# A change to a kernel

A Trainium2 kernel in raw Bass. Each change is traced through the code before it is run; then its result is given, and at the end why.

## The inputs

From the reference program:

~~~python
D_MODEL = 1024
BATCH = 1
SEQ = 256
DEPTH = 2
HEAD_DIM = 64
ATT_HEADS = D_MODEL // HEAD_DIM
ATT_WIDTH = ATT_HEADS * HEAD_DIM
ROT_DIM = HEAD_DIM // 4
ROPE_THETA = 500000.0
DILATED_PATTERNS = ((128, 1), (512, 4), (2048, 16))
MAX_REACH = 2048
Q_BLOCK = 128
SSM_WIDTH = D_MODEL // 2
SSM_GROUP = 16
SSM_GROUPS = SSM_WIDTH // SSM_GROUP
SSM_STATE = 64
POOL_WIDTH = 2 * D_MODEL
POOL_WINDOWS = (2, 4, 8, 16)
POOL_GROUP = POOL_WIDTH // len(POOL_WINDOWS)
EVEN_IN = 4 * ATT_WIDTH + 2 * SSM_WIDTH
EVEN_OUT = ATT_WIDTH + SSM_WIDTH
ODD_IN = 2 * POOL_WIDTH
N_EVEN = (DEPTH + 1) // 2
N_ODD = DEPTH // 2
RMS_EPS = 1e-6
RET_HEAD_DIM = 128
RET_WIDTH = D_MODEL // 2
RET_HEADS = RET_WIDTH // RET_HEAD_DIM
HGRN_HEAD_DIM = 128
HGRN_WIDTH = D_MODEL - RET_WIDTH
HGRN_HEADS = HGRN_WIDTH // HGRN_HEAD_DIM
MIX_WIDTH = RET_WIDTH + HGRN_WIDTH
IN_WIDTHS = [RET_WIDTH] * 4 + [HGRN_WIDTH] * 5
IN_COLS = sum(IN_WIDTHS)
RET_CHUNK = 128
HGRN_CHUNK = 64
ROPE_BASE = 10000.0
def setup_inputs(seed=0):
    out = dict(first_inputs(seed))
    for name, value in second_inputs(seed + 1).items():
        if name != "x":
            out[name + "_2"] = value
    return out
def setup_inputs(seed=0):
    import zlib
    import numpy as np
    out = dict(_drawn_inputs(seed))
    spreads = {}
    factors = {'ssm_a_re': 8.0,
     'ssm_glu_b': 5.917,
     'norm1_g_2': 2.822,
     'ret_norm_g_2': 6.363,
     'hgrn_norm_g_2': 6.573,
     'lower_bounds_2': 8.0,
     'norm2_g_2': 4.292,
     'final_norm_g_2': 2.832}
    for name, (base, spread) in spreads.items():
        noise = np.random.default_rng([zlib.crc32(name.encode()), seed]).standard_normal(out[name].shape)
        drawn = base * np.exp(spread * noise) if base else spread * noise
        out[name] = __import__('jax').numpy.asarray(drawn.astype(out[name].dtype))
    for name, factor in factors.items():
        out[name] = (out[name] * factor).astype(out[name].dtype)
    return out
~~~

## The kernel

This version passes the check below. Parts that the changes do not touch are left out, as marked.

~~~python
from contextlib import ExitStack
import math
import numpy as np
import concourse.bass as bass
from concourse import mybir
F32 = mybir.dt.float32
F32R = mybir.dt.float32r
U8 = mybir.dt.uint8
ALU = mybir.AluOpType
ACT = mybir.ActivationFunctionType
X = mybir.AxisListType.X
P = 128
S = 256
D = 1024
NT = S // P
DC = D // P
HEADS, HD = 16, 64
ROT = HD // 4
SSM_W, SSM_G, SSM_H, SSM_N = 512, 32, 16, 64
SSM_TILES = SSM_G * SSM_N // P
SL = 4
SB = S // SL
WINDOWS = (2, 4, 8, 16)
POOL_W = 2048
RH, RD = 4, 128
LEVELS = 8
NE, CAP, FF = 16, 32, 1024
EPS = 1e-6
RING = 6
# ... lines 30 to 52 left out
def constants():
# ... lines 54 to 58 left out
    mult = (d <= 128).astype(float) + ((d % 4 == 0) & (d <= 512)) + ((d % 16 == 0) & (d <= 2048))
# ... lines 60 to 76 left out
    put("slots", np.broadcast_to(np.arange(1, CAP + 1), (P, CAP)))
# ... lines 78 to 87 left out
    masks = np.zeros((P, LEVELS, P), np.float32)
    masks[:, 0] = a == b
    for l in range(1, LEVELS):
# ... lines 91 to 98 stand in the diff
        self.eng, self.sem, self.n = eng, sem, 0
    def go(self, ins):
        self.n += 1
        ins.then_inc(self.sem, 1)
    def settle(self):
        self.eng.wait_ge(self.sem, self.n)
    def link(self, ins):
        self.go(ins)
        self.settle()
def build(nc, a, out):
    with ExitStack() as ctx:
        def sb(name, shape, dt=F32):
            return ctx.enter_context(nc.sbuf_tensor(name, shape, dt))
        def sem(name):
            return ctx.enter_context(nc.semaphore(name))
        WORK = 17920
        shared = [("ring", [P, RING, SLOT]), ("xs", [P, NT, D]), ("xT", [P, DC, S]), ("work", [P, WORK])]
        with ExitStack() as names:
            ring, xs, xT, work = [names.enter_context(nc.sbuf_tensor(n, shape, F32)) for n, shape in shared]
        ring_r, xs_r, xT_r, work_r = [sb(n + "_parts", shape, F32R) for n, shape in shared]
# ... lines 119 to 125 left out
        DP = [ctx.enter_context(nc.psum_tensor(f"dense{i}", [P, 2, 512], F32)) for i in range(2)]
        WB = [ctx.enter_context(nc.psum_tensor(f"bank{i}", [P, 512], F32)) for i in range(4)]
# ... lines 128 to 133 left out
        ident = cn("ident")
        def area(at, pattern, **sizes):
            n = 1
            for v in sizes.values():
                n *= v
# ... lines 139 to 150 stand in the diff
        bpow = [area(B_AT + 2048 * f, "p (t n) -> p t n", t=SSM_TILES, n=P) for f in range(2)]
        cpow = [area(C_AT + 2048 * f, "p (t n) -> p t n", t=SSM_TILES, n=P) for f in range(2)]
        cs = area(6144, "p (f n) -> p f n", f=2, n=SSM_TILES * SB)
        u_steps = area(8192, "p (c i b) -> p c i b", c=4, i=SL, b=SB)
        u_blocks = area(9216, "p (t b) -> p t b", t=SSM_TILES, b=SB)
# ... lines 156 to 160 left out
        skip = sb("skip", [P, SSM_TILES])
        bmat = xs[:, 0, :].rearrange("p (t f m) -> p t f m", f=2, t=SSM_TILES)
        cmat = xs[:, 1, :].rearrange("p (f t m) -> p f t m", f=2, t=SSM_TILES)
        within = [xs[:, 1, P * t:P * t + P] for t in range(8)] + [area(16896 + P * t, "p (n) -> p n", n=P) for t in range(8)]
# ... lines 165 to 167 left out
        by_re = area(16896, "p (f t m) -> p f t m", f=2, t=SSM_TILES, m=32)
        by_im = row[:].rearrange("p (f t m) -> p f t m", f=2, t=SSM_TILES)
        steps = row[:].rearrange("p (t b) -> p t b", t=SSM_TILES)
        eps = sb("eps", [P, 1])
        warm = sb("warm", [P, 1])
        yg = uT
        sg = area(16896, "p (c s) -> p c s", c=4, s=S)
        esc = [area(14336 + 384 * b, "p (k n) -> p k n", k=3, n=P) for b in range(2)]
        escT = [area(15104 + 384 * b, "p (k n) -> p k n", k=3, n=P) for b in range(2)]
        nmax = area(15872, "p (h i) -> p h i", h=HEADS, i=NT)
# ... lines 178 to 187 stand in the diff
        gT = area(4096, "p (c s) -> p c s", c=16, s=S)
        poolm = area(12288, "p (w n) -> p w n", w=4, n=3 * P)
        part = lambda at: work_r[:, at:at + 4096].rearrange("p (c s) -> p c s", c=16)
        mix_hi, mix_lo = part(8192), part(13824)
        g_hi, g_lo = part(0), part(4096)
        x_lo = xs_r[:].rearrange("p i (c s) -> p c i s", c=DC)
# ... lines 194 to 199 left out
        x_lo2 = work_r[:, 4096:6144].rearrange("p (c i s) -> p c i s", c=DC, i=NT)
# ... lines 201 to 241 left out
        units = []
# ... lines 243 to 251 left out
        for n in range(8):
            units.append(by_columns(a["odd_w_in"][0], D, 512 * n, 512))
        for g in range(4):
            units.append(by_columns(a["pool_w"][0][g], 512, 0, 512))
        for k in range(4):
            units.append(by_rows(a["odd_w_out"][0], 4 * k, 4))
        FIRST2, OUT2, MOE = [], [], []
        for l in range(2):
            FIRST2.append(len(units))
            for lo in (3584, 2048, 2560, 3072, 0, 512, 1024, 4096, 1536):
                units.append(by_columns(a["w_in_2"][l], D, lo, 512))
            OUT2.append(len(units))
            for k in (1, 0):
                units.append(by_rows(a["w_out_2"][l], 4 * k, 4))
            MOE.append(len(units))
            units += [None] * (6 * NE)
# ... lines 268 to 294 stand in the diff
        def slot_mem(s):
            return ring[:, s, :] if s < RING else work[:, EXTRA_AT + (s - RING) * SLOT:EXTRA_AT + (s - RING + 1) * SLOT]
        hi_done = sem("hi_done")
        lo_done = sem("lo_done")
        pool_hi_done = sem("pool_hi_done")
        mix_lo_done = sem("mix_lo_done")
        g_hi_done = sem("g_hi_done")
# ... lines 302 to 307 stand in the diff
        bmat_in = sem("bmat_in")
        cmat_in = sem("cmat_in")
        pool_in = sem("pool_in")
# ... lines 311 to 317 left out
        xT_ready = sem("xT_ready")
# ... lines 319 to 321 left out
        pv_done = sem("pv_done")
# ... lines 323 to 330 left out
        skip_in = sem("skip_in")
# ... lines 332 to 335 left out
        within_ps = sem("within_ps")
        within_sb = sem("within_sb")
        drive_ps = sem("drive_ps")
# ... lines 339 to 343 left out
        yg_ready = sem("yg_ready")
# ... lines 345 to 354 left out
        o_sb = sem("o_sb")
# ... lines 356 to 408 left out
        def _(sp):
            sp.dma_start(x[:], a["x"][0].rearrange("(i p) n -> p i n", p=P)).then_inc(x_in, 16)
            sp.dma_start(vec[:], a["vectors"]).then_inc(small_in, 16)
            sp.dma_start(con[:], a["constants"]).then_inc(small_in, 16)
# ... lines 413 to 421 stand in the diff
                for u in range(FIRST2[l], MOE[l]):
                    load(u)
                halves = [a[n][l].rearrange("e (p k) n -> e p k n", k=DC) for n in ("w_gate_2", "w_up_2")]
                down = a["w_down_2"][l].rearrange("e (q p b) n -> e p q b n", p=P, b=2)
                def load_moe(e, j, turn=None):
                    u = MOE[l] + j
                    s = slot_no[u]
                    if turn is not None:
                        sp.wait_ge(unit_done, turn * (6 * TURN_E) + (u - WHEEL + 1))
                    elif j >= WHEEL:
                        sp.wait_ge(unit_done, u - WHEEL + 1)
                    elif s >= RING:
                        sp.wait_ge(gm_sb, 4 * (l + 1))
                    else:
                        sp.wait_ge(unit_done, free_at(place[u]))
                    j = j % 6
                    if j < 4:
                        src = halves[j % 2][bass.ds(e, 1), :, 4 * (j // 2):4 * (j // 2) + 4, :]
                        src, dst = src.rearrange("o p k n -> (o p) k n"), slot_mem(s).rearrange("p (k n) -> p k n", k=4)
                    else:
                        src = down[bass.ds(e, 1), :, 2 * (j - 4):2 * (j - 4) + 2, :, :]
                        src = src.rearrange("o p q b n -> (o p) q (b n)")
                        dst = slot_mem(s).rearrange("p (q n) -> p q n", q=2)
                    sp.dma_start(dst, src).then_inc(landed[s], 16)
                for j in range(6 * TURN_E):
                    load_moe(j // 6, j)
                with sp.Fori(1, NE // TURN_E) as turn:
                    for j in range(6 * TURN_E):
                        load_moe(turn * TURN_E + j // 6, j, turn)
                for j in range(6 * TURN_E * (NE // TURN_E), 6 * NE):
                    load_moe(j // 6, j)
            sp.wait_ge(final_done, NT)
            sp.dma_start(out.rearrange("(i p) n -> p i n", p=P), xs[:]).then_inc(out_sent, 16)
            sp.wait_ge(out_sent, 16)
        @block.gpsimd
        def _(gp):
            own = Chain(gp, pool_own)
            g = nc.gpsimd
            gp.wait_ge(x_in, 16)
            gp.dma_start(b_rows, a["ssm_b"].rearrange("p (c f n) -> p c f n", c=4, f=2)).then_inc(bmat_in, 16)
            lo, hi = VEC["ssm_d"]
            for i in range(SL):
                gp.dma_start(skip[32 * i:32 * i + 32, :].rearrange("p (j c) -> p j c", j=4),
# ... lines 465 to 470 stand in the diff
                angle = cs[:, :, 4 * SB * c:4 * SB * (c + 1)]
                own.link(g.tensor_tensor(angle[:, 1, :].rearrange("p (t b) -> p t b", t=4),
                                         cn("block_start").unsqueeze(1).to_broadcast([P, 4, SB]),
                                         small[:, 0, 4 * c:4 * c + 4].unsqueeze(2).to_broadcast([P, 4, SB]), ALU.mult))
                own.link(g.tensor_tensor(angle[:, 0, :], angle[:, 1, :], cn("quarter").to_broadcast([P, 4 * SB]), ALU.add))
                own.link(g.tensor_tensor(whole, angle, cn("round").unsqueeze(1).to_broadcast([P, 2, 4 * SB]), ALU.add))
                own.link(g.tensor_tensor(whole, whole, cn("unround").unsqueeze(1).to_broadcast([P, 2, 4 * SB]), ALU.add))
                g.tensor_tensor(angle, angle, whole, ALU.subtract).then_inc(frac_ready, 1)
                gp.wait_ge(frac_ready, c + 1)
            for w, t in enumerate((q_tok, k_tok)):
                gp.wait_ge(dense_out, 3 + 2 * w)
                hv = t.rearrange("p i (h c) -> p i h c", c=HD)
                for i in range(NT):
                    x1, x2 = hv[:, i, :, 0:8], hv[:, i, :, 8:16]
                    cc = cn("rope_c").rearrange("p (i c) -> p i c", i=NT)[:, i:i + 1, :].to_broadcast([P, HEADS, 8])
                    ss = cn("rope_s").rearrange("p (i c) -> p i c", i=NT)[:, i:i + 1, :].to_broadcast([P, HEADS, 8])
# ... lines 487 to 491 left out
                    g.tensor_tensor(x1, t4[0], t4[1], ALU.subtract).then_inc(rope_done, 1)
                    g.tensor_tensor(x2, t4[2], t4[3], ALU.add).then_inc(rope_done, 1)
                    gp.wait_ge(rope_done, 4 * w + 2 * i + 2)
            def high_part(u):
# ... lines 496 to 504 stand in the diff
            g.tensor_tensor(gs_lo, gsT, gs_hi.bitcast(F32), ALU.subtract).then_inc(gs_lo_done, 1)
            high_part(11)
            high_part(12)
            gp.wait_ge(pv_done, HEADS)
            gp.dma_start(poolm, a["pool_mat"].rearrange("p (w n) -> p w n", w=4)).then_inc(pool_in, 16)
            gp.wait_ge(x_ready, 2)
            gp.dma_start(row[:], a["post_norm"][1:2, :].partition_broadcast(P)).then_inc(row_in, 16)
            gp.wait_ge(x_ready, 4)
            n_rot = 0
            for l in range(2):
                for w, t in enumerate((rq_tok, rk_tok)):
                    gp.wait_ge(dense_out, 26 + 11 * l + 7 + w)
                    hv = t.rearrange("p i (h c) -> p i h c", c=RD)
                    for i in range(NT):
                        x1, x2 = hv[:, i, :, 0:64], hv[:, i, :, 64:128]
                        cc = cn("rot_c").rearrange("p (i c) -> p i c", i=NT)[:, i:i + 1, :].to_broadcast([P, RH, 64])
# ... lines 521 to 526 left out
                        g.tensor_tensor(x1, t4[0], t4[1], ALU.subtract).then_inc(rot_done, 1)
                        g.tensor_tensor(x2, t4[2], t4[3], ALU.add).then_inc(rot_done, 1)
                        n_rot += 2
                        gp.wait_ge(rot_done, n_rot)
                gp.wait_ge(sel_ready, l + 1)
                with gp.Fori(0, NE) as e:
                    gp.wait_ge(csel_sb, e + (NE * l + 1))
                    gp.wait_ge(gt_ps, e + ((NE + 1) * l + 1))
# ... lines 535 to 538 left out
            gp.wait_ge(rot_done, n_rot)
            gp.dma_start(row[:], a["final_norm_g_2"].rearrange("(o n) -> o n", o=1).partition_broadcast(P)).then_inc(row_in, 16)
        @block.scalar
        def _(act):
# ... lines 543 to 550 left out
            def rms(i, src):
                own.link(s.activation(xs[:, i, :], src, ACT.Square, accum_out=ssq[:, i:i + 1]))
                s.activation(std[:, i:i + 1], ssq[:, i:i + 1], ACT.Sqrt, scale=1.0 / D, bias=eps[:]).then_inc(std_ready, 1)
# ... lines 554 to 563 left out
            def tok_out(u, dst, lo, scale=1.0, d=None):
                act.wait_ge(unit_done, u + 1)
                s.activation(dst[:, :, lo:lo + 512], DP[u % 2 if d is None else d][:], ACT.Copy, scale=scale).then_inc(dense_out, 1)
            def t_out(u, dst, c0, func=ACT.Copy, d=None):
                act.wait_ge(unit_done, u + 1)
                s.activation(dst[:, c0:c0 + 4, :], DP[u % 2 if d is None else d][:].rearrange("p b (c s) -> p (b c) s", c=2),
# ... lines 570 to 578 left out
            s.activation(small[:, 2, :], small[:, 1, :], ACT.Ln).then_inc(tiny, 1)
            act.wait_ge(tiny_v, 1)
            s.activation(small[:, 5, :], small[:, 4, :], ACT.Exp).then_inc(tiny, 1)
            act.wait_ge(tiny, 3)
# ... lines 583 to 588 stand in the diff
            def sincos(c):
                act.wait_ge(frac_ready, c + 1)
                angle = cs[:, :, 4 * SB * c:4 * SB * (c + 1)]
                s.activation(angle, angle, ACT.Sin, scale=TURN).then_inc(cs_ready, 1)
            def blocks_in(j):
                act.wait_ge(u_ps, 1)
                s.activation(u_blocks.rearrange("p (c j) b -> p j c b", j=4)[:, j],
                             WB[j][:, 0:S].rearrange("p (c b) -> p c b", c=4), ACT.Copy).then_inc(u_sb, 1)
            def bpow_transposed(k):
                act.wait_ge(bt_ps, k + 1)
                both = bass.AP(tensor=cs.tensor, offset=B_AT + 2 * k * P, ap=[[WORK, P], [2048, 2], [P, 2], [1, P]])
                s.activation(both, WB[2 + k % 2][:].rearrange("p (f t n) -> p f t n", f=2, t=2), ACT.Copy).then_inc(bt_sb, 1)
            def gelu(c):
                act.wait_ge(y_ps, c + 1)
                s.activation(y_blocks[:, 4 * c:4 * c + 4, :], WB[2 + c % 2][:, 0:S].rearrange("p (t b) -> p t b", t=4),
                             ACT.Gelu_apprx_tanh).then_inc(yb_sb, 1)
            def tokens_out(i):
                act.wait_ge(yt_ps, 1)
                s.activation(yg.rearrange("p c (b i) -> p i c b", i=SL)[:, i],
                             WB[i][:, 0:S].rearrange("p (c b) -> p c b", c=4), ACT.Copy).then_inc(yg_ready, 1)
            def exps(h):
                act.wait_ge(sc_max, 2 * h + 2)
                s.activation(esc[h % 2][:, 0:1, :], esc[h % 2][:, 0:1, :], ACT.Exp, scale=-1.0,
                             bias=nmax[:, h, 0:1], accum_out=esum[:, h, 0:1]).then_inc(sc_exp, 1)
# ... lines 613 to 620 stand in the diff
            s.activation(u_steps, DP[0][:].rearrange("p z (c b i) -> p (z c) i b", c=2, i=SL), ACT.Copy).then_inc(dense_out, 1)
# ... lines 622 to 648 stand in the diff
            act.wait_ge(unit_done, 9)
# ... lines 650 to 655 stand in the diff
                t_out(n, gaT, 4 * (n - 9), ACT.Silu)
            for h in range(HEAD_STEPS[10][-1] - 1, HEADS):
                exps(h)
            high_part(13)
            high_part(14)
            norm_between(13, 1)
            high_part(15)
            for g in range(4):
                high_part(16 + g)
                tok_out(14 + g, u_tok, 512 * g)
                for b in range(2):
                    act.wait_ge(mix_ps, 2 * g + b + 1)
                    s.activation(mix_hi[:, 4 * g + 2 * b:4 * g + 2 * b + 2, :],
                                 WB[(2 * g + b) % 4][:].rearrange("p (c s) -> p c s", c=2), ACT.Copy).then_inc(mix_sb, 1)
            for g in range(4):
                high_part(20 + g)
                t_out(18 + g, gT, 4 * g, ACT.Silu)
            for g, more in enumerate(((24, 25), (26,), (27,), ())):
# ... lines 674 to 676 left out
                s.activation(g_hi[:, 4 * g:4 * g + 4, :], gT[:, 4 * g:4 * g + 4, :], ACT.Copy).then_inc(g_hi_done, 1)
# ... lines 678 to 684 left out
            for l in range(2):
# ... lines 686 to 697 left out
                def mixed_keys(n):
# ... lines 699 to 703 left out
                    s.activation(kmix[n % 2].rearrange("p (m r n) -> p m r n", r=2, n=half),
                                 bass.AP(tensor=q2.tensor, offset=K2_AT, ap=dims), ACT.Copy).then_inc(km_ready, 1)
# ... lines 706 to 724 left out
                for w, t in enumerate((rqT, rkT)):
                    act.wait_ge(rt_ps, 2 * l + w + 1)
                    for b in range(2):
                        s.activation(t[:, 2 * b:2 * b + 2, :], WB[b][:].rearrange("p (c s) -> p c s", c=2),
                                     ACT.Copy).then_inc(rt_sb, 1)
# ... lines 730 to 749 left out
                with act.Fori(0, NE) as e:
# ... lines 751 to 753 left out
                    s.activation(wselT, WB[1][:, 256:512].rearrange("p (i s) -> p i s", i=NT), ACT.Copy).then_inc(gt_sb, 1)
                    act.wait_ge(ht_ps, e + (NE * l + 1))
                    s.activation(hidT, WB[2][:, 0:256].rearrange("p (b c) -> p b c", b=2), ACT.Copy).then_inc(ht_sb, 1)
# ... lines 757 to 761 left out
        def _(dve):
            own = Chain(dve, dve_own)
            v = nc.vector
            tt, ts, stt = v.tensor_tensor, v.tensor_scalar, v.scalar_tensor_tensor
# ... lines 766 to 774 left out
            def gain_out(i, name, low=None):
                for half in range(2):
# ... lines 777 to 779 left out
                    if low is not None:
# ... lines 781 to 785 left out
                        tt(low[:, c, i, :], full, hi.bitcast(F32), ALU.subtract).then_inc(xT_ready, 1)
                        continue
                    tt(xT[:, 4 * half:4 * half + 4, i * P:(i + 1) * P],
                       WB[2 * i + half][:].rearrange("p (c s) -> p c s", c=4), g, ALU.mult).then_inc(xT_ready, 1)
            def norm_between(k, name):
                dve.wait_ge(row_in, 16 * k)
                for i in range(NT):
# ... lines 793 to 796 left out
                    tt(x[:, i, :], x[:, i, :], xs[:, i, :], ALU.add).then_inc(x_ready, 1)
# ... lines 798 to 824 left out
            tt(sm(9), sm(0), sm(11), ALU.subtract).then_inc(tiny_v, 1)
# ... lines 826 to 857 left out
            own.go(tt(sm(11), sm(11), sm(12), ALU.add))
            own.link(tt(sm(13), sm(13), sm(14), ALU.subtract))
# ... lines 860 to 864 left out
            own.go(tt(z[:, 0], by_re[:, 0], by_im[:, 1], ALU.subtract))
            own.link(stt(z[:, 1], by_im[:, 0], -1.0, by_re[:, 1], ALU.mult, ALU.subtract))
            for d in range(1, SL):
                times(z, sm(3), sm(4))
                z = pair(C_AT + 32 * d)
                own.go(tt(z[:, 0], by_re[:, 0], by_im[:, 1], ALU.add))
                own.link(tt(z[:, 1], by_re[:, 1], by_im[:, 0], ALU.subtract))
            v.memset(stat[:, 7, 0:1], 0.0).then_inc(cpow_ready, 1)
# ... lines 873 to 885 stand in the diff
                drive = WB[c % 2][:].rearrange("p (f n) -> p f n", f=2)
                st = state[c % 2]
                dve.wait_ge(cs_ready, c + 1)
                dve.wait_ge(drive_ps, c + 1)
# ... lines 890 to 893 left out
                own.settle()
                dve.wait_ge(drive_used, c + 1)
                own.go(tt(by_cos[:, 0, :], st[:, 0, :], by_sin[:, 1, :], ALU.add))
                own.link(tt(by_cos[:, 1, :], st[:, 1, :], by_sin[:, 0, :], ALU.subtract))
                r = steps[:, 4 * c:4 * c + 4, :].rearrange("p t b -> p (t b)")
                for f in range(2):
                    own.go(v.tensor_tensor_scan(st[:, f, :], r, by_cos[:, f, :], 0.0, ALU.mult, ALU.add))
                own.settle()
                own.go(tt(by_cos, st, cosb, ALU.mult))
                own.link(tt(by_sin, st, sinb, ALU.mult))
# ... lines 904 to 917 stand in the diff
                else:
                    dve.wait_ge(hi_done, SCALAR_HIGH.index(u) + 1)
                hi, lo = slot_of(u, True)
                if quarter is None:
                    tt(lo, slot_of(u), hi.bitcast(F32), ALU.subtract).then_inc(lo_done, 1)
# ... lines 923 to 930 stand in the diff
                    dve.wait_ge(sc_ps, h + 1)
                    if h >= 2:
                        dve.wait_ge(et_ps, h - 1)
                    v.tensor_tensor_reduce(esc[h % 2][:, 0, :], WB[h % 2][:, 0:P], am[:, 0:P], -1.0, -MASKED,
                                           ALU.add, ALU.min, nmax[:, h, 0:1]).then_inc(sc_max, 1)
                    v.tensor_tensor_reduce(esc[h % 2][:, 1:3, :].rearrange("p k n -> p (k n)"), WB[h % 2][:, P:3 * P],
                                           am[:, P:3 * P], -1.0, -MASKED, ALU.add, ALU.min,
                                           nmax[:, h, 1:2]).then_inc(sc_max, 1)
                if h >= 1:
                    dve.wait_ge(et_ps, h)
                    if h >= 3:
                        dve.wait_ge(pv_done, h - 2)
                    v.tensor_copy(escT[(h - 1) % 2].rearrange("p k n -> p (k n)"),
                                  WB[2][:, 0:3 * P]).then_inc(et_sb, 1)
                if h >= 5 and (h - 5) % 4 == 0:
                    spread_heads((h - 5) // 4)
                if h == 5:
# ... lines 948 to 955 stand in the diff
                both = slice(2 * b, 2 * b + 2)
                own.link(tt(mT0[:, both, :], WB[b][:].rearrange("p (c s) -> p c s", c=2), gaT[:, both, :], ALU.mult))
                own.link(v.tensor_copy(m0_hi[:, both, :], mT0[:, both, :]))
                tt(m0_lo[:, both, :], mT0[:, both, :], m0_hi[:, both, :].bitcast(F32), ALU.subtract).then_inc(at_sb, 1)
            low_part(13)
            low_part(14)
            norm_between(1, "pre1")
            low_part(15)
            for g in range(4):
                low_part(16 + g)
                for b in range(2):
# ... lines 967 to 969 left out
                    tt(mix_lo[:, c, :], WB[n % 4][:].rearrange("p (c s) -> p c s", c=2), mix_hi[:, c, :].bitcast(F32),
                       ALU.subtract).then_inc(mix_lo_done, 1)
            for g in range(4):
                low_part(20 + g)
            for g, more in enumerate(((24, 25), (), (26,), ())):
# ... lines 975 to 983 left out
                tt(g_lo[:, c, :], gT[:, c, :], g_hi[:, c, :].bitcast(F32), ALU.subtract).then_inc(g_lo_done, 1)
# ... lines 985 to 987 left out
            tt(lbt[:, 0, :], vc("lb1"), vc("lb0"), ALU.subtract).then_inc(lb_diff, 1)
            v.memset(ones[:], 1.0).then_inc(zero_set, 1)
            for l in range(2):
# ... lines 991 to 994 left out
                for d in range(2):
# ... lines 996 to 1003 left out
                    if d == 1:
                        tt(kdiag, k2[:, 0], k2[:, 1], ALU.add).then_inc(lv_ready, 1)
# ... lines 1006 to 1008 left out
                def pick(n):
                    dve.wait_ge(lv_ps, 9 * l + n + 1)
                    for tl in range(NT):
                        src = WB[2 * (n % 2) + tl][:].rearrange("p (h t) -> p h t", h=RH)
# ... lines 1013 to 1068 left out
                def merge(k):
                    gain, gate = ((f"ret_{l}", rgT), (f"hgrn_{l}", hgT))[k]
                    for b in range(2):
# ... lines 1072 to 1078 left out
                        tt(m_lo[:, both, :], mT[:, both, :], m_hi[:, both, :].bitcast(F32), ALU.subtract).then_inc(gm_sb, 1)
# ... lines 1080 to 1084 left out
                for j in range(NT):
                    tt(mix[:, j, 0:512].rearrange("p (h n) -> p h n", h=RH), WB[2 + j][:].rearrange("p (h n) -> p h n", h=RH),
                       stat[:, 3, 4 * j:4 * j + 4].unsqueeze(2).to_broadcast([P, RH, P]), ALU.mult).then_inc(mix_tok, 1)
                dve.wait_ge(dense_out, DO + 11)
                merge(0)
                for i in range(NT):
# ... lines 1091 to 1094 left out
                    tt(x[:, i, :], x[:, i, :], DP[i][:].rearrange("p b n -> p (b n)"), ALU.add).then_inc(x_ready, 1)
# ... lines 1096 to 1101 left out
                stt(stat[:, 5, 0:2], stat[:, 4, 0:2], -1.0, rstd[:], ALU.mult, ALU.mult).then_inc(lg_max, 1)
                dve.wait_ge(lg_exp, 2 * (l + 1))
                own.link(v.reciprocal(stat[:, 6, 2:4], stat[:, 6, 0:2]))
                tt(aff, affe, stat[:, 6, 2:4].unsqueeze(2).to_broadcast([P, NT, NE]), ALU.mult).then_inc(aff_sb, 1)
# ... lines 1106 to 1130 left out
                def choose(e, first=False):
                    if not first:
                        dve.wait_ge(wsel_sb, e * 2 + 2 * NE * l)
                    tt(csel, slot[:, :, bass.ds(e, 1)].to_broadcast([P, NT, CAP]),
                       cn("slots").unsqueeze(1).to_broadcast([P, NT, CAP]), ALU.is_equal).then_inc(csel_sb, 1)
# ... lines 1136 to 1153 left out
                for i in range(NT):
                    for b in range(2):
                        tt(x[:, i, 512 * b:512 * b + 512].rearrange("p (r n) -> p r n", r=2),
                           x[:, i, 512 * b:512 * b + 512].rearrange("p (r n) -> p r n", r=2),
                           DP[b][:, :, 256 * i:256 * i + 256], ALU.add).then_inc(x_ready, 1)
# ... lines 1159 to 1165 left out
            for i in range(NT):
                inverse(i)
                stt(xs[:, i, :], x[:, i, :], rstd[:, i:i + 1], row[:], ALU.mult, ALU.mult).then_inc(final_done, 1)
        @block.tensor
        def _(pe):
            mm, tr = nc.tensor.matmul, nc.tensor.transpose
            def arrived(u):
# ... lines 1173 to 1179 stand in the diff
                        step()
            def products(o, x_parts, y_parts, start, stop):
                mm(o, x_parts[0], y_parts[0], start=start, stop=False)
                mm(o, x_parts[0], y_parts[1], start=False, stop=False)
                return mm(o, x_parts[1], y_parts[0], start=False, stop=stop)
            def token_unit(u, act_T, d, slots=()):
                w = slot_of(u, u in SPLIT)
                nk = units[u][1]
                arrived(u)
                for i in range(NT):
                    for k in range(nk):
                        if k % (nk // 2) == 0:
                            ahead(slots, 2 * i + k // (nk // 2))
                        if u in SPLIT:
                            last = products(d[:, i, :], [t[:, k, i * P:(i + 1) * P] for t in act_T[:1]] +
                                            [act_T[1][:, k, i, :]], [t[:, k, :] for t in w], k == 0, k == nk - 1)
                        else:
                            last = mm(d[:, i, :], act_T[:, k, i, :], w[:, k, :], start=k == 0, stop=k == nk - 1)
                last.then_inc(unit_done, 1)
            def t_unit(u, act_T, d, slots=()):
                w = slot_of(u, u in SPLIT)
                nk = units[u][1]
                arrived(u)
                for c in range(4):
                    ahead(slots, c)
                    for k in range(nk):
                        if u in SPLIT:
                            last = products(d[:, c // 2, (c % 2) * S:(c % 2 + 1) * S].rearrange("p (i s) -> p i s", i=NT),
                                            [t[:, k, c * P:(c + 1) * P] for t in w],
                                            [act_T[0][:, k, :].rearrange("p (i s) -> p i s", i=NT), act_T[1][:, k]],
                                            k == 0, k == nk - 1)
                            continue
                        last = mm(d[:, c // 2, (c % 2) * S:(c % 2 + 1) * S], w[:, k, c * P:(c + 1) * P],
                                  act_T[:, k, :], start=k == 0, stop=k == nk - 1)
                last.then_inc(unit_done, 1)
# ... lines 1215 to 1242 left out
            def tile_in_xT():
                count["xT"] += 2
                pe.wait_ge(xT_ready, count["xT"])
# ... lines 1246 to 1281 left out
            def within_blocks(c):
                if c == 0:
                    pe.wait_ge(cpow_ready, 1)
                if c >= 2:
                    pe.wait_ge(within_sb, 4 * (c - 1))
                else:
                    pe.wait_ge(bt_sb, SSM_TILES // 2 - 1 + c)
# ... lines 1289 to 1296 left out
                last.then_inc(within_ps, 1)
            def drives(c):
                if c == 0:
                    pe.wait_ge(bt_sb, SSM_TILES // 2)
# ... lines 1301 to 1306 left out
                last.then_inc(drive_ps, 1)
            def outputs(c):
                pe.wait_ge(state_ready, 2 * c + 2)
                if c < 2:
                    pe.wait_ge(within_sb, 4 * (3 + c))
                else:
                    pe.wait_ge(yb_sb, c - 1)
                    pe.wait_ge(within_sb, SSM_TILES)
                for t in tiles_of(c):
                    o, at = WB[2 + c % 2][:, SB * (t % 4):SB * (t % 4) + SB], SB * (t % 4)
# ... lines 1317 to 1332 left out
            def qk_transposes(b):
                src = q_tok if b < 4 else k_tok
                if b == 0:
                    pe.wait_ge(rope_done, 8)
                    pe.wait_ge(yg_ready, 4)
# ... lines 1338 to 1344 left out
            def head_step(h):
                if h == 0:
                    pe.wait_ge(qk_sb, 8)
                if h < HEADS:
# ... lines 1349 to 1352 left out
                    mm(WB[h % 2][:, P:3 * P], qT[r, c, P:S], kT[r, c, :], start=True, stop=True).then_inc(sc_ps, 1)
# ... lines 1354 to 1361 left out
                if h >= 2:
                    g = h - 2
                    pe.wait_ge(et_sb, g + 1)
                    if g % 4 == 0 and g >= 4:
                        pe.wait_ge(o_sb, 2 * (g // 4))
                    o = WB[3][:].rearrange("p (h i n) -> p h i n", h=4, i=NT)[:, g % 4]
                    e = escT[g % 2]
                    vh = v_tok[:, :, g * HD:(g + 1) * HD]
                    mm(o[:, 0, :], e[:, 0, :], vh[:, 0, :], start=True, stop=True)
                    mm(o[:, 1, :], e[:, 1, :], vh[:, 0, :], start=True, stop=False)
                    mm(o[:, 1, :], e[:, 2, :], vh[:, 1, :], start=False, stop=True).then_inc(pv_done, 1)
            def at(step, n):
                return lambda: step(n)
            read_out = (1, 2, 3, 4, 5, 6, 7, 8, 12, 13, 14)
            t_unit(0, xT, DP[0], [[], [at(b_transposes, 0)], [], []])
            for m in range(1, 11):
                if m > 1:
                    pe.wait_ge(dense_out, read_out[m - 2])
# ... lines 1380 to 1395 stand in the diff
                      [[at(head_step, h) for h in range(HEAD_STEPS[11][c], HEAD_STEPS[11][c + 1])] for c in range(4)])
            pe.wait_ge(o_sb, 8)
            for b in range(4):
                for c in range(2):
                    for i in range(NT):
                        ch = 2 * b + c
                        last = tr(WB[b][:, (2 * c + i) * P:(2 * c + i + 1) * P], att[:, i, ch * P:(ch + 1) * P], ident)
                last.then_inc(at_ps, 1)
            for n in range(2):
                pe.wait_ge(at_sb, 2 * n + 2)
                rows_unit(12 + n, [[t[:, 4 * n + c, :] for c in range(4)] for t in (m0_hi, m0_lo)], False, n == 1)
# ... lines 1407 to 1442 left out
            for l in range(2):
# ... lines 1444 to 1579 left out
                def expert(e, j0, turn=None, more=True):
                    one = e + (NE * l + 1)
                    def in_place(j):
                        s = slot_no[MOE[l] + j0 + j]
                        had = 16 * count_in[MOE[l] + j0 + j]
                        pe.wait_ge(landed[s], had if turn is None else turn * (16 * (6 * TURN_E // WHEEL)) + had)
# ... lines 1586 to 1608 left out
                    for j in range(2):
                        w = in_place(4 + j)
                        for qq in range(2):
                            for b in range(2):
                                q = 2 * j + qq
                                for r in range(4):
                                    at = qq * 2 * FF + b * FF + 256 * r
# ... lines 1616 to 1638 left out
def layout(inputs):
    g = {k: np.asarray(v) for k, v in inputs.items()}
    cols = lambda v: v.reshape(-1, P).T
    states = lambda v: v.reshape(SSM_TILES, P).T
# ... lines 1643 to 1680 left out
~~~

## The check

Each version is built for the chip and then run in the instruction-level simulator with its race detector on. The run must end, and the outputs must be finite and agree with the reference within bounds. A version can fail by a data race, a semaphore race, a deadlock, NaN or inf, wrong values, a read of memory that it has not written, or a refusal by the build. The simulator fills memory that was never written with NaN and refuses most reads of bytes that still belong to an earlier tile.

## Change 1, to the kernel above

~~~diff
--- before.py
+++ after.py
@@ -91,8 +91,8 @@
         h = 1 << (l - 1)
         masks[:, l] = (a // (2 * h) == b // (2 * h)) & (a // h != b // h)
     return con, pool.reshape(P, -1), decay.reshape(P, -1), masks.reshape(P, -1)
-SSM_STEPS = {1: "U", 2: "G0 G1 G2 G3", 3: "G4 G5 G6 G7", 4: "V0 V1", 5: "T0 T1", 6: "T2 T3", 9: "Y0 V2", 10: "V3", 11: "Y1",
-             13: "Y2", 14: "Y3", 16: "R"}
+SSM_STEPS = {1: "U", 4: "G0 G1 G2 G3", 5: "G4 G5 G6 G7", 6: "V0 V1", 7: "T0 T1", 8: "T2 T3", 10: "V2", 11: "Y0", 12: "V3",
+             13: "Y1", 15: "Y2", 18: "Y3", 20: "R"}
 HEAD_STEPS = {8: (0, 1, 2, 2, 3), 9: (3, 4, 5, 7, 8), 10: (8, 9, 10, 12, 13), 11: (13, 14, 15, 17, 18)}
 class Chain:
     def __init__(self, eng, sem):
@@ -139,12 +139,12 @@
             assert at + n <= WORK, (at, n)
             return work[:, at:at + n].rearrange(pattern, **sizes)
         q_tok = area(0, "p (i n) -> p i n", i=NT, n=D)
-        k_tok = area(2048, "p (i n) -> p i n", i=NT, n=D)
+        k_tok = area(10240, "p (i n) -> p i n", i=NT, n=D)
         v_tok = area(4096, "p (i n) -> p i n", i=NT, n=D)
         gaT = area(6144, "p (c s) -> p c s", c=8, s=S)
         uT = area(8192, "p (c s) -> p c s", c=4, s=S)
         gsT = area(9216, "p (c s) -> p c s", c=4, s=S)
-        qT = area(10240, "p (c s) -> p c s", c=8, s=S)
+        qT = area(2048, "p (c s) -> p c s", c=8, s=S)
         kT = area(12288, "p (c s) -> p c s", c=8, s=S)
         mT0 = q_tok.rearrange("p i n -> p (i n)").rearrange("p (c s) -> p c s", c=8)
         B_AT, C_AT = 10240, 2048
@@ -178,10 +178,12 @@
         esum = area(15904, "p (h i) -> p h i", h=HEADS, i=NT)
         erec = area(15936, "p (h i) -> p h i", h=HEADS, i=NT)
         att = xs
-        x0_lo = work_r[:, 0:2048].rearrange("p (c i s) -> p c i s", c=DC, i=NT)
-        x0_hi = work_r[:, 2048:4096].rearrange("p (c s) -> p c s", c=DC)
+        x0_hi = ring_r[:, RING - 1, 0:2048].rearrange("p (c s) -> p c s", c=DC)
+        x0_lo = ring_r[:, RING - 1, 2048:4096].rearrange("p (c i s) -> p c i s", c=DC, i=NT)
+        yg_hi = work_r[:, 0:1024].rearrange("p (c s) -> p c s", c=4)
+        yg_lo = work_r[:, 16896:17920].rearrange("p (c i s) -> p c i s", c=4, i=NT)
         m0_lo = work_r[:, 0:2048].rearrange("p (c s) -> p c s", c=DC)
-        m0_hi = x0_hi
+        m0_hi = work_r[:, 2048:4096].rearrange("p (c s) -> p c s", c=DC)
         gs_hi = work_r[:, 8192:9216].rearrange("p (c s) -> p c s", c=4)
         gs_lo = work_r[:, 9216:10240].rearrange("p (c s) -> p c s", c=4)
         u_tok = area(0, "p (i n) -> p i n", i=NT, n=POOL_W)
@@ -268,27 +270,37 @@
         landed = [sem(f"landed{i}") for i in range(RING + EXTRA)]
         unit_done = sem("unit_done")
         WHOLE = (FIRST2[1],)
-        SPLIT = [u for u in range(9, len(units)) if units[u] and u not in WHOLE]
+        SPLIT = [u for u in range(3, len(units)) if units[u] and u not in WHOLE]
+        LAST_X = 10
         user, place, high_place, slot_no, count_in, loads = [], [], [], [], [], [0] * (RING + EXTRA)
+        extras = []
         for u in range(len(units)):
             extra = [(u - m) % WHEEL - 2 for m in MOE if 0 <= u - m < 6 * NE and 2 <= (u - m) % WHEEL < 2 + EXTRA]
             two = u in SPLIT and 2 * units[u][1] * units[u][2] > SLOT
+            extras.append(extra)
             place.append(None if extra else len(user))
             high_place.append(None if extra else place[u] + two)
-            slot_no.append(RING + extra[0] if extra else place[u] % RING)
+            user += [] if extra else [u] * (1 + two)
+        SWITCH = place[LAST_X + 1]
+        def ring_slot(t):
+            turn = (t - SWITCH) % RING
+            return t % (RING - 1) if t < SWITCH else RING - 1 if turn == RING - 1 else (SWITCH + turn) % (RING - 1)
+        for u in range(len(units)):
+            slot_no.append(RING + extras[u][0] if extras[u] else ring_slot(place[u]))
             loads[slot_no[u]] += 1
             count_in.append(loads[slot_no[u]])
-            user += [] if extra else [u] * (1 + two)
         POOL_HIGH = [11, 12]
         SCALAR_HIGH = [u for u in SPLIT if u not in POOL_HIGH]
         QUARTERED = [FIRST2[l] + n for l in range(2) for n in (6, 7)]
         def vector_lows(u):
             return sum(4 if v in QUARTERED else 1 for v in SPLIT if v <= u)
         def free_at(t):
-            return user[t - RING] + 1 if t >= RING else None
+            if t < SWITCH + RING - 1:
+                return user[t - (RING - 1)] + 1 if t >= RING - 1 else None
+            return LAST_X + 1 if t == SWITCH + RING - 1 else user[t - RING] + 1
         def slot_of(u, parts=None):
             _, k, n = units[u]
-            of = lambda mem, t, at=0: mem[:, t % RING, at:at + k * n].rearrange("p (k n) -> p k n", k=k)
+            of = lambda mem, t, at=0: mem[:, ring_slot(t), at:at + k * n].rearrange("p (k n) -> p k n", k=k)
             if not parts:
                 return of(ring, place[u])
             return of(ring_r, high_place[u], SLOT // 2 if high_place[u] == place[u] else 0), of(ring_r, place[u])
@@ -302,6 +314,8 @@
         x_hi_done = sem("x_hi_done")
         x_lo_done = sem("x_lo_done")
         gs_lo_done = sem("gs_lo_done")
+        yg_hi_done = sem("yg_hi_done")
+        yg_lo_done = sem("yg_lo_done")
         g_lo_done = sem("g_lo_done")
         small_in = sem("small_in")
         x_in = sem("x_in")
@@ -413,9 +427,9 @@
             sp.wait_ge(x_in, 16)
             def load(u):
                 src, k, n = units[u]
-                if place[u] >= RING:
+                if free_at(place[u]):
                     sp.wait_ge(unit_done, free_at(place[u]))
-                sp.dma_start(slot_of(u), src).then_inc(landed[place[u] % RING], 16)
+                sp.dma_start(slot_of(u), src).then_inc(landed[slot_no[u]], 16)
             for u in range(FIRST2[0]):
                 load(u)
             for l in range(2):
@@ -465,6 +479,9 @@
                              a["vectors"][:, lo:hi].rearrange("(j m) c -> m j c", j=4)).then_inc(skip_in, 16)
             gp.wait_ge(xt_ps, 4)
             gp.dma_start(cmat, a["ssm_c"].rearrange("p (f t m) -> p f t m", f=2, t=SSM_TILES)).then_inc(cmat_in, 16)
+            gp.wait_ge(x_hi_done, 1)
+            g.tensor_tensor(x0_lo, xT[:].rearrange("p c (i s) -> p c i s", i=NT),
+                            x0_hi.bitcast(F32).rearrange("p c (i s) -> p c i s", i=NT), ALU.subtract).then_inc(x_lo_done, 1)
             gp.wait_ge(small_in, 32)
             gp.wait_ge(phi_ready, 1)
             for c in range(4):
@@ -496,9 +513,6 @@
                 gp.wait_ge(landed[slot_no[u]], 16 * count_in[u])
                 gp.wait_ge(unit_done, free_at(high_place[u]))
                 g.tensor_copy(slot_of(u, True)[0], slot_of(u)).then_inc(pool_hi_done, 1)
-            gp.wait_ge(x_hi_done, 1)
-            g.tensor_tensor(x0_lo, xT[:].rearrange("p c (i s) -> p c i s", i=NT),
-                            x0_hi.bitcast(F32).rearrange("p c (i s) -> p c i s", i=NT), ALU.subtract).then_inc(x_lo_done, 1)
             gp.wait_ge(ssm_done, 1)
             gp.dma_start(row[:], a["post_norm"][0:1, :].partition_broadcast(P)).then_inc(row_in, 16)
             own.link(g.tensor_copy(gs_hi, gsT))
@@ -583,6 +597,8 @@
             s.activation(small[:, 6, :], small[:, 5, :], ACT.Ln).then_inc(tiny, 1)
             act.wait_ge(tiny_v, 2)
             s.activation(small[:, 8:10, :], small[:, 8:10, :], ACT.Sin, scale=TURN).then_inc(tiny, 1)
+            act.wait_ge(xT_ready, 4)
+            s.activation(x0_hi, xT[:], ACT.Copy).then_inc(x_hi_done, 1)
             for k in range(2):
                 act.wait_ge(bmat_ps, 1)
                 s.activation(bmat[:, 8 * k:8 * k + 8].rearrange("p t f m -> p (t f m)"), WB[k][:], ACT.Copy).then_inc(bmat_sb, 1)
@@ -613,8 +629,8 @@
                 s.activation(esc[h % 2][:, 1:3, :], esc[h % 2][:, 1:3, :], ACT.Exp, scale=-1.0,
                              bias=nmax[:, h, 1:2], accum_out=esum[:, h, 1:2]).then_inc(sc_exp, 1)
             def high_part(u):
-                act.wait_ge(landed[place[u] % RING], 16 * count_in[u])
-                if high_place[u] > place[u]:
+                act.wait_ge(landed[slot_no[u]], 16 * count_in[u])
+                if high_place[u] > place[u] and free_at(high_place[u]):
                     act.wait_ge(unit_done, free_at(high_place[u]))
                 s.activation(slot_of(u, True)[0], slot_of(u), ACT.Copy).then_inc(hi_done, 1)
             act.wait_ge(unit_done, 1)
@@ -622,27 +638,37 @@
             act.wait_ge(masks_set, 1)
             for j in range(4):
                 blocks_in(j)
+            high_part(3)
+            for c in range(4):
+                sincos(c)
             for k in range(SSM_TILES // 2):
                 bpow_transposed(k)
-            for c in range(4):
-                sincos(c)
             tok_out(1, q_tok, 0, HD ** -0.5)
+            high_part(4)
             tok_out(2, q_tok, 512, HD ** -0.5)
-            for c in range(4):
-                gelu(c)
+            gelu(0)
+            high_part(5)
+            act.wait_ge(drive_ps, 4)
             tok_out(3, k_tok, 0)
+            gelu(1)
+            gelu(2)
+            tok_out(4, k_tok, 512)
+            high_part(6)
+            gelu(3)
+            tok_out(5, v_tok, 0)
+            high_part(7)
             for i in range(SL):
                 tokens_out(i)
-            tok_out(4, k_tok, 512)
-            high_part(9)
-            tok_out(5, v_tok, 0)
-            high_part(10)
             tok_out(6, v_tok, 512)
+            high_part(8)
             for b in range(8):
                 act.wait_ge(qk_ps, b + 1)
                 dst = (qT if b < 4 else kT)[:, 2 * (b % 4):2 * (b % 4) + 2, :]
                 s.activation(dst, WB[b % 4][:].rearrange("p (c s) -> p c s", c=2), ACT.Copy).then_inc(qk_sb, 1)
-            s.activation(x0_hi, xT[:], ACT.Copy).then_inc(x_hi_done, 1)
+                if b == 4:
+                    s.activation(yg_hi, yg, ACT.Copy).then_inc(yg_hi_done, 1)
+                if b == 5:
+                    high_part(9)
             t_out(7, gsT, 0, ACT.Silu)
             for h in range(HEAD_STEPS[8][-1] - 1):
                 exps(h)
@@ -650,6 +676,7 @@
             for c in range(4):
                 s.activation(sg[:, c, :], DP[0][:, c // 2, (c % 2) * S:(c % 2 + 1) * S], ACT.Sigmoid,
                              bias=vc("glu_b", c)).then_inc(dense_out, 1)
+            high_part(10)
             for n in (9, 10):
                 for h in range(HEAD_STEPS[n - 1][-1] - 1, min(HEAD_STEPS[n][-1] - 1, HEADS)):
                     exps(h)
@@ -873,13 +900,7 @@
             tt(steps, sm(2).unsqueeze(2).to_broadcast([P, SSM_TILES, SB]),
                cn("not_first").unsqueeze(1).to_broadcast([P, SSM_TILES, SB]), ALU.mult).then_inc(dve_own, 1)
             own.n += 1
-            dve.wait_ge(skip_in, 16 * SL)
-            for t in range(SSM_TILES):
-                dve.wait_ge(within_ps, t // 4 + 1)
-                stt(within[t], ident, skip[:, 4 * (t % 4) + t // 4:4 * (t % 4) + t // 4 + 1], WB[2 + t // 4 % 2][:, P * (t % 4):P * (t % 4) + P], ALU.mult,
-                    ALU.add).then_inc(within_sb, 1)
-            own.settle()
-            for c in range(4):
+            def states(c):
                 here = slice(4 * SB * c, 4 * SB * (c + 1))
                 cosb = cs[:, 0:1, here].to_broadcast([P, 2, 4 * SB])
                 sinb = cs[:, 1:2, here].to_broadcast([P, 2, 4 * SB])
@@ -904,14 +925,6 @@
                 tt(st[:, 0, :], by_cos[:, 0, :], by_sin[:, 1, :], ALU.subtract).then_inc(state_ready, 1)
                 tt(st[:, 1, :], by_cos[:, 1, :], by_sin[:, 0, :], ALU.add).then_inc(state_ready, 1)
                 dve.wait_ge(state_ready, 2 * c + 2)
-            def spread_heads(hb):
-                dve.wait_ge(pv_done, 4 * hb + 4)
-                own.link(v.reciprocal(erec[:, 4 * hb:4 * hb + 4, :], esum[:, 4 * hb:4 * hb + 4, :]))
-                for i in range(NT):
-                    src = WB[3][:].rearrange("p (h i n) -> p i h n", h=4, i=NT)[:, i]
-                    rec = erec[:, 4 * hb:4 * hb + 4, i:i + 1].to_broadcast([P, 4, HD])
-                    tt(att[:, i, 256 * hb:256 * hb + 256].rearrange("p (h n) -> p h n", h=4), src, rec,
-                       ALU.mult).then_inc(o_sb, 1)
             def low_part(u, quarter=None):
                 if u in POOL_HIGH:
                     dve.wait_ge(pool_hi_done, POOL_HIGH.index(u) + 1)
@@ -923,8 +936,33 @@
                     return
                 k = slice(units[u][1] * quarter // 4, units[u][1] * (quarter + 1) // 4)
                 tt(lo[:, k], slot_of(u)[:, k], hi[:, k].bitcast(F32), ALU.subtract).then_inc(lo_done, 1)
+            own.settle()
+            states(0)
+            low_part(3)
+            dve.wait_ge(skip_in, 16 * SL)
+            for t in range(SSM_TILES):
+                dve.wait_ge(within_ps, t // 4 + 1)
+                stt(within[t], ident, skip[:, 4 * (t % 4) + t // 4:4 * (t % 4) + t // 4 + 1], WB[2 + t // 4 % 2][:, P * (t % 4):P * (t % 4) + P], ALU.mult,
+                    ALU.add).then_inc(within_sb, 1)
+            states(1)
+            low_part(4)
+            states(2)
+            low_part(5)
+            states(3)
+            for u in (6, 7, 8):
+                low_part(u)
+            dve.wait_ge(yg_hi_done, 1)
+            tt(yg_lo, yg.rearrange("p c (i s) -> p c i s", i=NT), yg_hi.bitcast(F32).rearrange("p c (i s) -> p c i s", i=NT),
+               ALU.subtract).then_inc(yg_lo_done, 1)
             low_part(9)
-            low_part(10)
+            def spread_heads(hb):
+                dve.wait_ge(pv_done, 4 * hb + 4)
+                own.link(v.reciprocal(erec[:, 4 * hb:4 * hb + 4, :], esum[:, 4 * hb:4 * hb + 4, :]))
+                for i in range(NT):
+                    src = WB[3][:].rearrange("p (h i n) -> p i h n", h=4, i=NT)[:, i]
+                    rec = erec[:, 4 * hb:4 * hb + 4, i:i + 1].to_broadcast([P, 4, HD])
+                    tt(att[:, i, 256 * hb:256 * hb + 256].rearrange("p (h n) -> p h n", h=4), src, rec,
+                       ALU.mult).then_inc(o_sb, 1)
             am = cn("attmask")
             for h in range(HEADS + 1):
                 if h < HEADS:
@@ -948,8 +986,8 @@
                     dve.wait_ge(dense_out, 12)
                     own.link(tt(sg, sg, yg, ALU.mult))
                     tt(gsT, gsT, sg, ALU.mult).then_inc(ssm_done, 1)
-                if h in (9, 13):
-                    low_part(11 if h == 9 else 12)
+                if h in (6, 11, 16):
+                    low_part({6: 10, 11: 11, 16: 12}[h])
             spread_heads(3)
             for b in range(4):
                 dve.wait_ge(at_ps, b + 1)
@@ -1173,7 +1211,7 @@
                 if u in SPLIT:
                     pe.wait_ge(lo_done, vector_lows(u))
                 else:
-                    pe.wait_ge(landed[place[u] % RING], 16 * count_in[u])
+                    pe.wait_ge(landed[slot_no[u]], 16 * count_in[u])
             def ahead(slots, n):
                 if n < len(slots):
                     for step in slots[n]:
@@ -1380,16 +1418,17 @@
                 if m < 7:
                     slots = [[at(SSM_STEP[w[0]], int(w[1:] or 0)) for w in SSM_STEPS.get(4 * (m - 1) + c, "").split()]
                              for c in range(4)]
-                    token_unit(m, xT[:].rearrange("p k (i s) -> p k i s", i=NT), DP[m % 2], slots)
+                    if m == 3:
+                        pe.wait_ge(x_lo_done, 1)
+                    token_unit(m, (x0_hi, x0_lo) if m >= 3 else xT[:].rearrange("p k (i s) -> p k i s", i=NT), DP[m % 2],
+                               slots)
                 elif m == 7:
-                    t_unit(m, xT, DP[m % 2], [[at(qk_transposes, 2 * c), at(qk_transposes, 2 * c + 1)] for c in range(4)])
+                    t_unit(m, (x0_hi, x0_lo), DP[m % 2], [[at(qk_transposes, 2 * c), at(qk_transposes, 2 * c + 1)] for c in range(4)])
                 else:
                     if m == 8:
-                        pe.wait_ge(yg_ready, 4)
+                        pe.wait_ge(yg_lo_done, 1)
                     b = HEAD_STEPS[m]
-                    if m == 9:
-                        pe.wait_ge(x_lo_done, 1)
-                    t_unit(m, yg if m == 8 else (x0_hi, x0_lo), DP[m % 2], [[at(head_step, h) for h in range(b[c], b[c + 1])] for c in range(4)])
+                    t_unit(m, (yg_hi, yg_lo) if m == 8 else (x0_hi, x0_lo), DP[m % 2], [[at(head_step, h) for h in range(b[c], b[c + 1])] for c in range(4)])
             pe.wait_ge(gs_lo_done, 1)
             pe.wait_ge(dense_out, 14)
             rows_unit(11, [[t[:, c, :] for c in range(4)] for t in (gs_hi, gs_lo)], True, False,
~~~

### Trace

1. The hunks, in order.
 - `SSM_STEPS` moves PE steps to later units; V2 now precedes Y0.
 - `k_tok` moves to work 10240 and `qT` to 2048.
 - `x0_hi`/`x0_lo` move to ring slot 5; `yg_hi` (0..1024) and `yg_lo` (16896..17920) are new; `m0_hi` stays at 2048.
 - `SPLIT` starts at 3; `ring_slot`, `SWITCH` and a new `free_at` appear.
 - Semaphores `yg_hi_done` and `yg_lo_done` are new.
 - SP `load` follows the new slots; the gp `x0_lo` subtract moves earlier.
 - Act gets `x0_hi` early, `high_part(3..8)`, and reordered `sincos`, `gelu`, `tok_out`.
 - DVE turns its loop into `states(c)`, with `low_part`s between.
 - PE uses split operands for units 3 to 8.

2. Places. `x0_lo` ends at 4096 in a slot, and an 8x512 unit fills 4096, so SLOT is taken as 4096 (its line is left out). Units 0, 1, 2 take places 0, 1, 2. Units 3 to 7 take pairs 3/4, 5/6, 7/8, 9/10, 11/12. Unit 8 (4x512, twice 2048) fits one slot, place 13. Unit 9 takes 14/15, unit 10 takes 16/17, unit 11 takes 18/19. `SWITCH = place[LAST_X + 1]` = 18.

3. `ring_slot`: t = 0..17 gives t % 5, so slot 5 is untouched. t = 18..22 gives 3, 4, 0, 1, 2, t = 23 gives 5, t = 24 gives 3. Last holders: t=18 in slot 3 follows t=13, and `user[t - (RING - 1)]` names exactly 13; t=22 follows 17. t=23 waits `LAST_X + 1` = 11, that is unit 10 done. t=24 follows 18 through `user[t - RING]`. From 18 on the period is 6, as the looped MoE loads and `count_in` need. The map holds.

4. Does something else sit in slot 5 before `x0_hi`? The former loop loaded unit 5 there with no wait, so nothing needed it then. The next writer is the high part of unit 13 (t=23), which waits `unit_done` 11; units 3 to 10 have read it by then.

5. `x0` parts. Act: `act.wait_ge(xT_ready, 4)`, copy, `x_hi_done`. gp waits it and subtracts. PE at m==3 waits `x_lo_done`, which carries the high part transitively. Could Act's wait for xT hold up its own inputs? The `bmat` copies after it wait `bmat_ps`; the normalisation's `rms` precedes it on Act. The xT path uses nothing that Act does afterwards in the printed lines.

6. Early trips on PE. Unit 2 is steps 4..7: G0-7, V0 V1, T0 T1. Act reaches the `bpow_transposed` loop after `blocks_in`, `high_part(3)` (place 4, no free wait) and `sincos` (gp `frac_ready`), none needing unit 2. V0 finds `bt_sb` 8. DVE runs `states(0)` on `drive_ps` 1, then `low_part(3)` on `hi_done` 1, so unit 3's `lo_done` 1 comes. T2 waits `within_sb` 4, which DVE makes from T0 next.

7. Middle. `high_part(4)` needs `unit_done` 2; `low_part(4)` follows `states(1)`; unit 4 waits `lo_done` 2. Act then does `tok_out(2)`, `gelu(0)` (Y0 in unit 3), `high_part(5)` (free_at(8) = 4), then `drive_ps` 4 from V3 at unit 4's first slot. Unit 4 needs only `dense_out` 3 and `lo_done` 2, both earlier. Unit 5 needs `dense_out` 4 and `lo_done` 3. Y3 in unit 5 wants `yb_sb` 2, which `gelu(1)` supplies after `tok_out(3)`. `gelu(3)` precedes `tok_out(5)`, and Y3 sits before unit 5's end. No cycle.

8. V2 now precedes Y0: does DVE's `states(2)` overwrite `state[0]` while Y0 reads? `drive_ps` 3 no longer implies Y0. In the old table V3 (10) already preceded Y1 (11), so `drive_ps` 4 never covered `state[1]` either; the guard would lie among the lines left out inside the loop body, which the diff carries over intact. This cannot be closed from print alone. If that guard waits on `y_ps`, Y0 needs only `state_ready` 2 and `within_sb` 12, so it does not hang.

9. Bank reuse by V2 and V3. V2 writes WB[0] inside unit 3, after PE waited `lo_done` 1, which DVE gives after `states(0)`. V3 follows `lo_done` 2, after `states(1)`. Y0 into WB[2] waits `within_sb` 12. R follows Y3, which waited `state_ready` 8, and its tiles' earlier `gelu` reads are on Act before; R's own waits are left out.

10. `k_tok` over `bpow[0]` (10240..12288): written after `drive_ps` 4. T3 was issued before V3, and the Trainium skill states that matmuls start and complete in program order, so within reads are over too. `qT` (2048..4096) lies over `cpow[0]`, written after `qk_ps`, past Y3. `v_tok` over `cpow[1]` still follows `gelu(3)`.

11. `yg_hi` over `q_tok` row 0: written at b == 4 after `qk_ps` 5, when the four q transposes are done. `yg_lo` lies over `within[8..15]`: DVE waits `yg_hi_done`, past Y3. It also shares 16896..17920 with `sg`: Act writes `sg` only after `unit_done` 9, when unit 8 has read it. `m0_hi` over `qT` follows `at_ps`, after the last scores.

12. Later units. `high_part(9)` at b == 5 needs `unit_done` 7 for load and place 15, and unit 6 is finished. Unit 8 waits `yg_lo_done` and `lo_done` 6. `low_part(10)` runs in DVE h=6 with Act's part after the sigmoids; unit 10 then has `lo_done` 8. h=11 needs gp's unit 11 (free_at(19) = 10, unit 9 done); heads 8 to 12 run in unit 10, so it is met. h=16 needs free_at(21) = 11; heads 13 to 17 run in unit 11. gp reaches it after `ssm_done` at h=5.

13. DVE removed waits: `own.settle()` before the states is kept ahead of `states(0)`; `within` reaches PE through `within_sb`. `steps` is settled before the scan. Operand shapes: `act_T[1][:, k, i, :]` fits `x0_lo`; unit 8 has nk = 4, as `yg_hi` has four chunks. Float32r copies by Act and subtracts by gp and DVE are forms already used here.

14. Weighing. No cycle, bank clash or unmatched count was found. The riskiest new access is `state[0]` in `states(2)` against Y0, whose guard is unprinted but was needed by the earlier order as well, for `state[1]`. Of the new overlays, `k_tok` over `bpow` is closed by `act.wait_ge(drive_ps, 4)`. The forecast is a pass.

Verdict before the run: it passes the check (chance of passing: 80 in 100).

### Result

The version passed the check. It also gave the right result on a Trainium2 chip.

## Why change 1 passed

A near version failed with a data race:

~~~text
RaceCondition: Single-core race (core 0)
READ(ring) without proper synchronization with prior op WRITE(ring_parts) which is DVE instruction #144, but this READ is only synchronized with DVE instructions through #141.
Prior Instruction I-1612 : DVE TensorTensor wait:S[hi_done]>=7 out=[dt.float32r@ring_parts_set+16384:[[24576, 128], [1, 4096]]] in=[dt.float32@ring_set+16384:[[24576, 128], [1, 4096]], dt.float32@ring_parts_set:[[24576, 128], [1, 4096]]] op=AluOpType.subtract  update:S[lo_done]++1
[cut]
~~~

From that version to this one:

~~~diff
--- before.py
+++ after.py
@@ -964,6 +964,4 @@
                     tt(att[:, i, 256 * hb:256 * hb + 256].rearrange("p (h n) -> p h n", h=4), src, rec,
                        ALU.mult).then_inc(o_sb, 1)
-            low_part(9)
-            low_part(10)
             am = cn("attmask")
             for h in range(HEADS + 1):
~~~

It holds because each split unit is reduced once, in place. `low_part` writes `lo` into `slot_of(u, True)[1]`, a float32r view of the very bytes that `slot_of(u)` reads. Unit 9 takes places 14 and 15, so the raw tile and `lo` are in slot 4 and the high part in slot 0.

The near version kept the old `low_part(9)` and `low_part(10)` before `am = cn("attmask")`, so unit 9 was split twice. The message fits the first split: `hi_done>=7` is unit 9's count, `ring_parts_set+16384` is slot 4 (4 x 4096), and its second input is slot 0. The READ that the cut message leaves unnamed is the second `low_part(9)`: of the two calls that differ, it alone reads `ring` slot 4 (unit 10 is in slots 1 and 2), and it has no wait on DVE instruction #144.

The deciding rule: the Trainium skill's Vector engine page says its per-op DRAIN does not make a same-engine read after write safe; on the Vector engine such a pair needs a wait or an explicit drain between, and the message enforces it. Here `low_part(9)` stands once, after `yg_lo`, and `low_part(10)` only at h = 6.

Not run: the stale `low_part(10)` would also hang, since DVE would await `hi_done` 8 before the head loop while `high_part(10)` follows `exps`, which awaits `sc_max` from that loop. A second split would also take `lo - hi` and add to `lo_done`.

The trace in hindsight. The forecast was right. Steps 2, 7 and 12 decided it: the places and the `lo_done`, `hi_done` and `free_at` counts recompute, and the message confirms slots 4 and 0 for unit 9. The trace never noted that `low_part` overwrites its own input, so that each unit must be split once.

Step 4, "units 3 to 10 have read it by then", is false for unit 8, which takes `(yg_hi, yg_lo)`.

Step 7, "Unit 4 needs only `dense_out` 3 and `lo_done` 2", is false: Y1 and Y2 inside it also await `state_ready` 4 and 6, `within_sb` 16, and Y2 `yb_sb` 1; V3 comes before them.

Step 8's `state[0]` guard, step 5's `rms` calls and part of step 9 rested on left-out lines; the pass settles them for the checker, and the chip run gave right results.

To carry over. When an in-place split of a buffer is moved within one engine's program, check that the old call is gone: a second call reads its own output with no wait between, and shifts the semaphore count.
